# A change to a kernel

A Trainium2 kernel in raw Bass. Each change is traced through the code before it is run; then its result is given, and at the end why.

## The inputs

From the reference program:

~~~python
D_MODEL = 2048
BATCH = 1
SEQ = 256
DEPTH = 1
HG_HEADS = 16
HG_KDIM = 128
HG_VDIM = D_MODEL // HG_HEADS
HG_FDIM = HG_HEADS * HG_KDIM
HG_VWIDTH = HG_HEADS * HG_VDIM
HG_CHUNK = 64
MLA_HEADS = 16
Q_LORA = 512
KV_LORA = 512
QK_NOPE = 128
QK_ROPE = 64
V_DIM = 128
QK_DIM = QK_NOPE + QK_ROPE
ROPE_THETA = 10000.0
ATTN_BLOCK = 128
FF_MULT = 256
D_FF = ((8 * D_MODEL + 3 * FF_MULT - 1) // (3 * FF_MULT)) * FF_MULT
N_MOD = 6
EPS = 1e-6
IN_SIZES = (HG_FDIM, HG_FDIM, HG_VWIDTH, HG_VWIDTH,
            Q_LORA, KV_LORA, QK_ROPE,
            D_MODEL, D_MODEL)
IN_WIDTH = sum(IN_SIZES)
kernel_name = "hybrid_hgrn2_mla_swiglu_sandwich_adaln"
_drawn_inputs = setup_inputs
def setup_inputs(seed: int = 0) -> dict:
    key = jax.random.key(seed)
    ks = jax.random.split(key, 24)
    f32 = jnp.float32
    def nrm(k, shape, scale):
        return jax.random.normal(k, shape, f32) * scale
    def gain(k, shape):
        return 1.0 + 0.02 * jax.random.normal(k, shape, f32)
    L = DEPTH
    x = jax.random.normal(ks[0], (BATCH, SEQ, D_MODEL), f32)
    c = jax.random.normal(ks[1], (BATCH, D_MODEL), f32)
    offset = jax.random.randint(ks[2], (BATCH, 1), 0, 4096, dtype=jnp.int32)
    positions = (jnp.arange(SEQ, dtype=jnp.int32)[None, :] + offset).astype(jnp.int32)
    return {
        "x": x,
        "c": c,
        "positions": positions,
        "w_ada": nrm(ks[3], (L, D_MODEL, N_MOD * D_MODEL), 0.5 * D_MODEL ** -0.5),
        "b_ada": nrm(ks[4], (L, N_MOD * D_MODEL), 0.01),
        "g_pre_mix": gain(ks[5], (L, D_MODEL)),
        "w_in": nrm(ks[6], (L, D_MODEL, IN_WIDTH), D_MODEL ** -0.5),
        "lb_logits": nrm(ks[7], (DEPTH + 1, HG_FDIM), 0.1),
        "g_hg_out": gain(ks[8], (L, HG_VDIM)),
        "w_o_hg": nrm(ks[9], (L, HG_VWIDTH, D_MODEL), HG_VWIDTH ** -0.5),
        "g_q_lora": gain(ks[10], (L, Q_LORA)),
        "w_uq": nrm(ks[11], (L, Q_LORA, MLA_HEADS * QK_DIM), Q_LORA ** -0.5),
        "g_kv_lora": gain(ks[12], (L, KV_LORA)),
        "w_ukv": nrm(ks[13], (L, KV_LORA, MLA_HEADS * (QK_NOPE + V_DIM)), KV_LORA ** -0.5),
        "w_o_mla": nrm(ks[14], (L, MLA_HEADS * V_DIM, D_MODEL), (MLA_HEADS * V_DIM) ** -0.5),
        "w_out": nrm(ks[15], (L, D_MODEL, D_MODEL), D_MODEL ** -0.5),
        "g_post_mix": gain(ks[16], (L, D_MODEL)),
        "g_pre_ffn": gain(ks[17], (L, D_MODEL)),
        "w_gate_up": nrm(ks[18], (L, D_MODEL, 2 * D_FF), D_MODEL ** -0.5),
        "w_down": nrm(ks[19], (L, D_FF, D_MODEL), D_FF ** -0.5),
        "g_post_ffn": gain(ks[20], (L, D_MODEL)),
    }
def setup_inputs(seed=0):
    import zlib
    import numpy as np
    out = dict(_drawn_inputs(seed))
    spreads = {}
    factors = {'b_ada': 3.388,
     'g_pre_mix': 7.182,
     'lb_logits': 8.0,
     'g_hg_out': 8.0,
     'g_q_lora': 8.0,
     'g_kv_lora': 8.0,
     'g_post_mix': 8.0,
     'g_pre_ffn': 21.473,
     'g_post_ffn': 34.071}
    for name, (base, spread) in spreads.items():
        noise = np.random.default_rng([zlib.crc32(name.encode()), seed]).standard_normal(out[name].shape)
        drawn = base * np.exp(spread * noise) if base else spread * noise
        out[name] = __import__('jax').numpy.asarray(drawn.astype(out[name].dtype))
    for name, factor in factors.items():
        out[name] = (out[name] * factor).astype(out[name].dtype)
    return out
~~~

## The kernel

This version passes the check below. Parts that the changes do not touch are left out, as marked.

~~~python
from contextlib import ExitStack
import concourse.bass as bass
from concourse import mybir
F32 = mybir.dt.float32
F32R = mybir.dt.float32r
I32 = mybir.dt.int32
ACT = mybir.ActivationFunctionType
ALU = mybir.AluOpType
AX = mybir.AxisListType
P = 128
TT = 2
T = TT * P
D = 2048
KD = D // P
NW = 512
KC = 2
GD = D // NW
CD = KD // KC
HPG = NW // P
NG = D // NW
ROPE = 64
HR = ROPE // 2
LORA = 512
CL = LORA // P // KC
CR = NW // P // KC
D_FF = 5632
NF = D_FF // NW
N_MOD = 6
EPS = 1e-6
SCALE = float(P + ROPE) ** -0.5
RING = 4
AHEAD = RING - 1
LEVELS = [64, 32, 16, 8, 4, 2, 1]
ADA_A = 3
TWO_PI_HI, TWO_PI_MID = 6.28125, 0.00193500518798828125
TWO_PI_LO = 6.283185307179586 - TWO_PI_HI - TWO_PI_MID
ROUND = 12582912.0
C_C, C_BADA = 0, KD
C_GPRE, C_GPOST, C_GPRE2, C_GPOST2 = (C_BADA + N_MOD * KD + KD * i for i in range(4))
C_GQ = C_GPOST2 + KD
C_GKV = C_GQ + LORA // P
C_LB = C_GKV + LORA // P
C_END = C_LB + 2 * KD
K_ID, K_NEG, K_ONE, K_GHG, K_FREQ = 0, P, 2 * P, 3 * P, 4 * P
K_POW = K_FREQ + HR
K_END = K_POW + TT * HPG
SH_M, SC_M, GA_M, SH_F, SC_F, GA_F = (i * KD for i in range(N_MOD))
class Place:
    def __init__(self, chunk, group, chunks=0, groups=0, i=0):
        self.chunk, self.group, self.chunks, self.groups, self.i = chunk, group, chunks, groups, i
    def slot(self, c):
        return (self.chunk + c) % RING
    def turn(self, c):
        return (self.chunk + c) // RING + self.i * (self.chunks // RING)
    def through(self, c):
        return self.i * self.chunks + (self.chunk + c + 1)
    def pair(self, g):
        return (self.group + g) % 2
    def starts(self, c):
        return self.chunks == 0 and self.chunk + c < RING
    def fresh(self, g):
        return self.groups == 0 and self.group + g < 2
    def freed(self, g):
        return self.i * (self.groups // 2) + (self.group + g) // 2
def build(nc, x, vectors, consts, masks, positions, ada0, ada1, w_c, w_kr, w_uqn, w_uqr, w_uk, w_uv, w_hf,
          w_hq, w_hi, w_hg, w_omla, w_ohg, w_ga, w_gb, w_out, w_gate, w_up, w_down, out):
    ctx = ExitStack()
    with ctx:
        def sb(name, shape, dt=F32):
            return ctx.enter_context(nc.sbuf_tensor(name, shape, dt))
        raw = sb("raw", [P, RING, KC * NW])
# ... lines 72 to 74 left out
        ada_acc = sb("ada_acc", [P, 2, NW])
        hT_hi = sb("hT_hi", [P, KD, T], F32R)
        hT_lo = sb("hT_lo", [P, KD, T], F32R)
        cT_hi = sb("cT_hi", [P, 2, LORA // P, T], F32R)
        cT_lo = sb("cT_lo", [P, 2, LORA // P, T], F32R)
        ya = sb("ya", [P, TT, D])
# ... lines 81 to 95 left out
        vec = sb("vec", [P, C_END])
# ... lines 97 to 100 left out
        mods = sb("mods", [P, N_MOD * KD])
# ... lines 102 to 104 left out
        csilu = sb("csilu", [P, KD])
# ... lines 106 to 112 left out
        PS = ctx.enter_context(nc.psum_tensor("PS", [P, 8, NW], F32))
        XA, XB = 4, 6
# ... lines 115 to 120 left out
        def differences(eng, L):
            d = dec[:, L % 2]
            if L == len(LEVELS):
                b = tiles(flat(bT))
                end = b[:, :, 0, P - 1:P].broadcast_to([P, HPG, P])
                return eng.tensor_tensor(tiles(d)[:, :, 0, :], end, b[:, :, 0, :], ALU.subtract)
            m = LEVELS[L]
            b, d = halves(flat(bT), m), halves(d, m)
            end = b[:, :, 0, m - 1:m].broadcast_to([P, HPG * P // m, m])
            eng.tensor_tensor(d[:, :, 1, :], b[:, :, 1, :], end, ALU.subtract)
            return eng.tensor_tensor(d[:, :, 0, :], end, b[:, :, 0, :], ALU.subtract)
        def diagonal(k):
            return (qT, kT)[k // (2 * HPG)][:, k % (2 * HPG)]
        def banks(b):
            return PS[:, b:b + 2, :]
        def by_tile(b):
            return PS[:, b:b + 2, :].rearrange("p b (i s) -> p (b i) s", s=P)
        def by_ktile(b):
            return PS[:, b:b + 2, :].rearrange("p b (k t) -> p (b k) t", t=T)
        def flat_banks(b):
            return PS[:, b:b + 2, :].rearrange("p b c -> p (b c)")
        def gates(j):
            return dec[:, j, :].rearrange("p (t c) -> p t c", t=TT)
        def pairs(t, kp):
            return t[:, 2 * kp:2 * kp + 2, :].rearrange("p k t -> p (k t)")
        def flat(t):
            return t[:].rearrange("p i s -> p (i s)")
        def tiles(f):
            return f.rearrange("p (h two s) -> p h two s", two=2, s=P)
        def halves(f, m):
            return f.rearrange("p (x two m) -> p x two m", two=2, m=m)
        sems = {}
        def sig(name):
            if name not in sems:
                sems[name] = ctx.enter_context(nc.semaphore(name))
            return sems[name]
        raw_loaded = [sig(f"raw_loaded{s}") for s in range(RING)]
        ada_loaded = [sig(f"ada_loaded{s}") for s in range(2)]
        pair_free = [sig("pair_free0"), sig("pair_free1")]
        hi_ready, lo_ready, multiplied = sig("hi_ready"), sig("lo_ready"), sig("multiplied")
        ADA0 = 2 * GD * CD
        QUARTERS = GD
        ADA_Q = ADA0 // QUARTERS
        W_Q = 2 * CD // QUARTERS
        KP_Q = KD // 2 // QUARTERS
        def ada_turns(pl, c):
            return (min(pl.turn(c) + 1, QUARTERS) if pl.chunks == 0 else QUARTERS) * (ADA_Q // RING)
        ADA_STEPS = 2 * GD * KD
        def freed_by(p, groups):
            return (groups - p + 1) // 2
        N_C = 2 * CD + 1
        A_UQ, A_UK, A_UR, A_UV = 0, CL, 2 * CL, 3 * CL
        A_HF = 4 * CL
        A_HQ, A_HI, A_HG = A_HF + CD, A_HF + 2 * CD, A_HF + 3 * CD
        A_OM = A_HF + 4 * CD
        A_OH = A_OM + GD * CR
        A_N = A_OH + GD * CR
        AG = 8 + 2 * GD
        B_GATE = N_C + NG * A_N
        G_GATE = 3 + NG * AG
        B_OUT, G_OUT = B_GATE + GD * 2 * CD, G_GATE + 2 * GD
        B_FF, G_FF = B_OUT + GD * CD, G_OUT + GD
        F_N = 2 * CD + GD * CR
        B_FF1, G_FF1 = B_FF + 2 * CD, G_FF + 2
        B_LAST, G_LAST = B_FF1 + (NF - 1) * F_N, G_FF1 + (NF - 1) * (2 + GD)
        def place_c():
            return Place(0, 0)
        def place_a(g):
            return Place(N_C, 3, A_N, AG, g)
        def place_gate(n):
            return Place(B_GATE, G_GATE, 2 * CD, 2, n)
        def place_out(n):
            return Place(B_OUT, G_OUT, 2 * CD, 2, n)
        def place_ff(n):
            return Place(B_FF1 - F_N, G_FF1 - (2 + GD), F_N, 2 + GD, n)
        ADA_GATE = NG * ADA_A
        ada_step = sig("ada_step")
        A_ADA, G_ADA = 3, 4
        DECAY = [31 + 3 * L // 2 for L in range(len(LEVELS) + 1)]
        LEAD = 2
        block = ctx.enter_context(nc.Block())
        @block.sync
        def _(sp):
            sp.dma_start(vec[:], vectors).then_inc(sig("vectors_loaded"), 16)
            sp.dma_start(pos[:], positions).then_inc(sig("positions_loaded"), 16)
            sp.dma_start(con[:], consts).then_inc(sig("constants_loaded"), 16)
            def load_ada0(c):
                sp.dma_start(raw[:, c % RING], ada0[c]).then_inc(raw_loaded[c % RING], 16)
            for c in range(RING):
                load_ada0(c)
            sp.dma_start(ya[:], x).then_inc(sig("x_loaded"), 16)
            sp.dma_start(msk[:], masks).then_inc(sig("masks_loaded"), 16)
            for n in range(QUARTERS):
                for c in range(0 if n else RING, ADA_Q):
                    if c < RING:
                        sp.wait_ge(lo_ready, (n - 1) * W_Q + c + 1)
                    else:
                        sp.wait_ge(ada_step, (n * ADA_Q + c - RING + 1) * KC)
                    load_ada0(n * ADA_Q + c)
                for c in range(W_Q):
                    sp.wait_ge(ada_step, ((n + 1) * ADA_Q - RING + c + 1) * KC)
                    sp.dma_start(raw[:, c], w_c[n * W_Q + c]).then_inc(raw_loaded[c], 16)
            def load(pl, c, src, width=NW):
                sp.wait_ge(lo_ready, pl.through(c) - RING)
                sp.dma_start(raw[:, pl.slot(c), 0:KC * width], src).then_inc(raw_loaded[pl.slot(c)], 16)
            def load_ada(group, a):
                sp.wait_ge(ada_step, group * KD + (ADA_STEPS + (a - 1) * KC))
                sp.dma_start(ada_raw[:, a % 2], ada1[group * CD + a]).then_inc(ada_loaded[a % 2], 16)
            load(place_c(), 2 * CD, w_kr)
            with sp.Fori(0, NG) as g:
# ... lines 231 to 247 left out
            with sp.Fori(0, GD // 2) as n:
                pl = place_out(n)
                for c in range(2 * CD):
                    load(pl, c, w_out[n * 2 + c // CD, c % CD])
            sp.wait_ge(sig("gated"), GD)
            sp.dma_start(yb[:], x).then_inc(sig("x_again"), 16)
            first = Place(B_FF, G_FF)
            for c in range(2 * CD):
# ... lines 256 to 267 left out
            for n in range(GD):
                sp.wait_ge(sig("x_final"), TT * (n + 1))
                sp.dma_start(out[:, :, n * NW:(n + 1) * NW], yb[:, :, n * NW:(n + 1) * NW])\
                  .then_inc(sig("stored"), 16)
            sp.wait_ge(sig("stored"), 16 * GD)
        @block.scalar
        def _(act):
            def high(pl, c, width=NW):
                act.wait_ge(raw_loaded[pl.slot(c)], (pl.turn(c) + ada_turns(pl, c) + 1) * 16)
                if not pl.starts(c):
                    act.wait_ge(multiplied, pl.through(c) - RING)
                w = KC * width
                nc.scalar.activation(whi[:, pl.slot(c), 0:w], raw[:, pl.slot(c), 0:w], ACT.Copy)\
                  .then_inc(hi_ready, 1)
            def from_pair(pl, g, c, dst, func=ACT.Copy, free=True, done=None):
                act.wait_ge(multiplied, pl.through(c))
                p = pl.pair(g)
                i = nc.scalar.activation(dst, banks(2 * p), func)
                i.then_inc(pair_free[p] if free else sig(done), 1)
            def square_sum(src, junk, to):
                return nc.scalar.activation(junk, src, ACT.Square, accum_out=to)
            act.wait_ge(sig("vectors_loaded"), 16)
            nc.scalar.activation(csilu[:], vec[:, C_C:C_C + KD], ACT.Sigmoid).then_inc(sig("c_sigmoid"), 1)
            act.wait_ge(sig("x_loaded"), 16)
            for tt in range(TT):
                if tt:
                    act.wait_ge(sig("x_squared"), tt)
                square_sum(ya[:, tt], all_dec, stat[:, tt:tt + 1]).then_inc(sig("x_squared"), 1)
            act.wait_ge(sig("lb_centred"), 2)
            nc.scalar.activation(lb[:, 1:3], lb[:, 1:3], ACT.Exp).then_inc(sig("lb_exp"), 1)
# ... lines 298 to 301 left out
            for tt in range(TT):
                nc.scalar.activation(ya[:, tt], ya[:, tt], ACT.Copy, scale=stat[:, tt:tt + 1])\
                  .then_inc(sig("x_scaled"), 1)
            for kp in range(KD // 2):
                act.wait_ge(sig("x_transposed"), kp + 1)
                nc.scalar.activation(xT[:, kp], PS[:, kp % 4, :], ACT.Copy).then_inc(sig("xT_copied"), 1)
            pl = place_c()
            for n in range(QUARTERS):
                for c in range(n * W_Q, (n + 1) * W_Q):
                    high(pl, c)
                for kp in range(n * KP_Q, (n + 1) * KP_Q):
                    act.wait_ge(sig("h_scaled"), kp + 1)
                    nc.scalar.activation(pairs(hT_hi, kp), xT[:, kp], ACT.Copy).then_inc(sig("h_high"), 1)
            high(pl, 2 * CD)
            for j, dst in enumerate((stage, side)):
# ... lines 317 to 332 left out
            with act.Fori(0, NG) as g:
                pl = place_a(g)
                def highs(a, b):
                    for c in range(a, b):
                        high(pl, c, NW // 2 if A_UR <= c < A_UV else NW)
# ... lines 338 to 392 left out
                for c in range(29, A_N + AHEAD):
                    highs(c, c + 1)
                    if c + 1 in DECAY:
                        L = DECAY.index(c + 1)
# ... lines 397 to 456 left out
            def hidden_high(n):
                act.wait_ge(sig("ff_transposed"), n)
                nc.scalar.activation(oT_hi[:], by_ktile(XA), ACT.Copy).then_inc(sig("ff_high"), 1)
# ... lines 460 to 489 left out
        def _(pool):
            def power(src, width, name, count=0):
                pool.wait_ge(sig(name + "_mean"), count + 1)
                nc.gpsimd.tensor_tensor(src, src, con[:, K_POW:K_POW + width], ALU.pow)\
                  .then_inc(sig(name + "_rsqrt"), 1)
            pool.wait_ge(sig("constants_loaded"), 16)
            power(stat[:, 0:TT], TT, "trunk")
            pool.wait_ge(sig("x_transposed"), KD // 2)
            nc.gpsimd.memset(ya[:], 0.0).then_inc(sig("sums_zeroed"), 1)
            for j in range(2):
                power(stat[:, 4 + 2 * j:6 + 2 * j], TT, "c", j)
            pool.wait_ge(sig("h_low"), KD // 2)
            nc.gpsimd.memset(yb[:], 0.0).then_inc(sig("sums_zeroed"), 1)
            with pool.Fori(0, NG) as g:
# ... lines 504 to 512 left out
            power(stat[:, 10:10 + TT], TT, "trunk", 2)
            nc.gpsimd.memset(ya[:], 0.0).then_inc(sig("sums_zeroed"), 1)
            power(stat[:, 12:12 + TT], TT, "trunk", 3)
        @block.tensor
        def _(pe):
            def multiply(pl, g, n, c0, a, b, hi, lo, width=NW, kt0=0):
                p = pl.pair(g)
                for c in range(a, b):
                    if c == 0 and not pl.fresh(g):
                        pe.wait_ge(pair_free[p], pl.freed(g))
                    pe.wait_ge(lo_ready, pl.through(c0 + c))
                    s = pl.slot(c0 + c)
                    for tt in range(TT):
                        for k in range(KC):
                            kt = kt0 + c * KC + k
                            tok = slice(tt * P, (tt + 1) * P)
                            cols = slice(k * width, (k + 1) * width)
                            o = PS[:, 2 * p + tt, 0:width]
                            start, stop = c == 0 and k == 0, c == n - 1 and k == KC - 1
                            nc.tensor.matmul(o, hi[:, kt, tok], whi[:, s, cols], start=start, stop=False)
                            nc.tensor.matmul(o, hi[:, kt, tok], wlo[:, s, cols], start=False, stop=False)
                            last = nc.tensor.matmul(o, lo[:, kt, tok], whi[:, s, cols], start=False, stop=stop)
                    last.then_inc(multiplied, 1)
            def transpose_group(src, bank):
                for h in range(HPG):
                    for tt in range(TT):
                        last = nc.tensor.transpose(PS[:, bank + h // 2, ((h % 2) * TT + tt) * P:][:, 0:P],
                                                   src[:, tt, h * P:(h + 1) * P], ident)
                return last
            def transpose_pair(src, kp, bank):
                for j in range(2):
                    for tt in range(TT):
                        k = 2 * kp + j
                        last = nc.tensor.transpose(PS[:, bank, (j * TT + tt) * P:][:, 0:P],
                                                   src[:, tt, k * P:(k + 1) * P], ident)
                return last
            def attend():
                for h in range(HPG):
                    cols = slice(h * P, (h + 1) * P)
                    nc.tensor.matmul(PS[:, XB, cols], pT[:, 2 * h], v[:, 0, cols], start=True, stop=True)
                    nc.tensor.matmul(PS[:, XB + 1, cols], pTx[:, h], v[:, 0, cols], start=True, stop=False)
                    last = nc.tensor.matmul(PS[:, XB + 1, cols], pT[:, 2 * h + 1], v[:, 1, cols],
                                            start=False, stop=True)
                return last
            def sum_rows(acc, bank, at=0):
                for j in range(NW // P):
                    last = nc.tensor.matmul(PS[:, bank, at + j:at + j + 1], acc[:, j * P:(j + 1) * P], ones[:, 0:1],
                                            start=True, stop=True)
                return last
            pe.wait_ge(sig("constants_loaded"), 16)
            pe.wait_ge(sig("x_scaled"), TT)
            for kp in range(KD // 2):
                if kp >= 4:
                    pe.wait_ge(sig("xT_copied"), kp - 3)
                transpose_pair(ya, kp, kp % 4).then_inc(sig("x_transposed"), 1)
            pl = place_c()
            pe.wait_ge(sig("xT_copied"), KD // 2)
            for n in range(QUARTERS):
                for q in range(2 * n, 2 * n + 2):
                    pe.wait_ge(ada_step, KD * (q + 1))
                    sum_rows(ada_acc[:, q % 2], XA, q * (NW // P)).then_inc(sig("ada0_summed"), 1)
                pe.wait_ge(sig("h_low"), (n + 1) * KP_Q)
                for j in range(2):
                    multiply(pl, j, CD, 2 * n + 2 * j, 2 * n, 2 * n + 2, hT_hi, hT_lo)
            pe.wait_ge(sig("c_normed"), TT)
            transpose_group(stage, XA).then_inc(sig("c_transposed"), 1)
            pe.wait_ge(pair_free[pl.pair(2)], pl.freed(2))
            pe.wait_ge(lo_ready, pl.through(2 * CD))
            for tt in range(TT):
                for k in range(KD):
                    o = PS[:, 2 * pl.pair(2) + tt, 0:ROPE]
                    tok, cols, s = slice(tt * P, (tt + 1) * P), slice(k * ROPE, (k + 1) * ROPE), pl.slot(2 * CD)
                    nc.tensor.matmul(o, hT_hi[:, k, tok], whi[:, s, cols], start=k == 0, stop=False)
# ... lines 586 to 588 left out
            pe.wait_ge(sig("c_normed"), 2 * TT)
            transpose_group(side, XB).then_inc(sig("c_transposed"), 1)
            pe.wait_ge(sig("kr_rotated"), 1)
            pe.wait_ge(sig("c_scaled"), 4)
# ... lines 593 to 596 left out
            with pe.Fori(0, NG) as g:
                pl = place_a(g)
                def hf(a, b):
                    multiply(pl, 4, CD, A_HF, a - A_HF, b - A_HF, hT_hi, hT_lo)
                def hq(a, b):
                    multiply(pl, 5, CD, A_HQ, a - A_HQ, b - A_HQ, hT_hi, hT_lo)
                def after_hq(c):
                    if c < A_HG:
                        multiply(pl, 6, CD, A_HI, c - A_HI, c + 1 - A_HI, hT_hi, hT_lo)
                    elif c < A_OM:
                        multiply(pl, 7, CD, A_HG, c - A_HG, c + 1 - A_HG, hT_hi, hT_lo)
                    else:
                        n, k = (c - A_OM) // CR, (c - A_OM) % CR
                        multiply(pl, 8 + n, CR, A_OM + n * CR, k, k + 1, attT_hi, attT_lo)
# ... lines 611 to 620 left out
                pe.wait_ge(pair_free[pl.pair(1)], pl.freed(1) + 1)
                transpose_group(side, XB).then_inc(sig("k_transposed"), 1)
                pe.wait_ge(sig("qT_copied"), g + 1)
                hf(9, 10)
# ... lines 625 to 641 left out
                last.then_inc(sig("scored"), 1)
                pe.wait_ge(ada_step, g * (ADA_A * KD) + (ADA_STEPS + KD))
                sum_rows(ada_acc[:, 0], XB + 1).then_inc(sig("ada_summed_a"), 1)
                hf(12, 16)
                hq(16, 17)
# ... lines 647 to 656 left out
                attend().then_inc(sig("att_summed"), 1)
                pe.wait_ge(ada_step, g * (ADA_A * KD) + (ADA_STEPS + 2 * KD))
                sum_rows(ada_acc[:, 1], XA).then_inc(sig("ada_summed_b"), 1)
                hq(20, 22)
                pe.wait_ge(sig("mods_b"), g + 1)
# ... lines 662 to 664 left out
                pe.wait_ge(pair_free[pl.pair(4)], pl.freed(4) + 1)
                transpose_group(stage, XB).then_inc(sig("hf_transposed"), 1)
                hq(23, 24)
                after_hq(24)
# ... lines 669 to 672 left out
                for c in range(26, A_OH):
# ... lines 674 to 681 left out
                    if c + 2 in DECAY[:-1]:
                        L = DECAY.index(c + 2)
# ... lines 684 to 695 left out
                    if c + 2 == DECAY[-1]:
                        L = len(LEVELS)
# ... lines 698 to 724 left out
            def spread_gain(which):
                pe.wait_ge(sig("gain_diagonal"), which * KD)
                for k in range(KD):
                    last = nc.tensor.matmul(PS[:, XA + k // 4, (k % 4) * P:][:, 0:P], ones,
                                            diagonal(k),
                                            start=True, stop=True)
                last.then_inc(sig("gain_spread"), 1)
            pe.wait_ge(sig("mods_d"), GD)
            spread_gain(1)
            for kp in range(KD // 2):
# ... lines 735 to 738 left out
                pe.wait_ge(sig("gated"), kp // 2 + 1)
                transpose_pair(ya, kp, XA + kp % 4).then_inc(sig("m_transposed"), 1)
            with pe.Fori(0, GD // 2) as n:
                pl = place_out(n)
# ... lines 743 to 763 left out
            def hidden_transposed(pl):
                pe.wait_ge(pair_free[pl.pair(-1)], pl.freed(-1) + 1)
                transpose_group(stage, XA).then_inc(sig("ff_transposed"), 1)
# ... lines 767 to 783 left out
        def _(dve):
            def low(pl, c, width=NW):
                dve.wait_ge(hi_ready, pl.through(c))
                w = KC * width
                s = pl.slot(c)
                nc.vector.tensor_tensor(wlo[:, s, 0:w], raw[:, s, 0:w], whi[:, s, 0:w].bitcast(F32), ALU.subtract)\
                  .then_inc(lo_ready, 1)
            def ada_chunk(group, a, j):
                dve.wait_ge(ada_loaded[a % 2], (group * (CD // 2) + (a // 2 + 1)) * 16)
                for k in range(KC):
# ... lines 794 to 797 left out
                    else:
                        dve.wait_ge(ada_step, group * KD + (ADA_STEPS + at))
                        last = nc.vector.scalar_tensor_tensor(
                            out=ada_acc[:, j], in0=part, scalar=csilu[:, at:at + 1], in1=ada_acc[:, j],
                            op0=ALU.mult, op1=ALU.add)
                    last.then_inc(ada_step, 1)
            def piece(group, name):
                at = group * (NW // P)
                nc.vector.tensor_tensor(mods[:, bass.ds(at + 2 * KD, NW // P)], PS[:, XA if name == "b" else XB + 1, 0:NW // P],
                                        vec[:, bass.ds(at + (C_BADA + 2 * KD), NW // P)], ALU.add)\
                  .then_inc(sig("mods_" + name), 1)
            dve.wait_ge(sig("vectors_loaded"), 16)
            dve.wait_ge(sig("c_sigmoid"), 1)
            nc.vector.tensor_tensor(csilu[:], csilu[:], vec[:, C_C:C_C + KD], ALU.mult).then_inc(sig("c_silu"), 1)
            l0, l1 = vec[:, C_LB:C_LB + KD], vec[:, C_LB + KD:C_LB + 2 * KD]
            nc.vector.tensor_tensor(lb[:, 0], l0, l1, ALU.max).then_inc(sig("lb_max"), 1)
# ... lines 814 to 821 left out
            for tt in range(TT):
                nc.vector.tensor_scalar(ang[:, tt * HR:(tt + 1) * HR], con[:, K_FREQ:K_FREQ + HR],
                                        posf[:, tt:tt + 1], None, ALU.mult).then_inc(sig("angle_step"), 1)
            dve.wait_ge(sig("angle_step"), 2)
            nc.vector.tensor_scalar(turns, ang, 1.0 / 6.283185307179586, ROUND, ALU.mult, ALU.add)\
              .then_inc(sig("angle_step"), 1)
            dve.wait_ge(sig("angle_step"), 3)
            nc.vector.tensor_scalar(turns, turns, -ROUND, None, ALU.add).then_inc(sig("angle_step"), 1)
            for i, part in enumerate((TWO_PI_HI, TWO_PI_MID, TWO_PI_LO)):
                dve.wait_ge(sig("angle_step"), 4 + i)
                nc.vector.scalar_tensor_tensor(out=ang, in0=turns, scalar=-part, in1=ang, op0=ALU.mult, op1=ALU.add)\
                  .then_inc(sig("angle_step"), 1)
            dve.wait_ge(sig("angle_step"), 7)
            nc.vector.tensor_scalar(ang, ang, 3.1415925, -3.1415925, ALU.min, ALU.max).then_inc(sig("angle_ready"), 1)
            def rsqrt_of(src, n, name, count=0, between=None):
                nc.vector.tensor_scalar(src, src, 1.0 / n, EPS, ALU.mult, ALU.add).then_inc(sig(name + "_mean"), 1)
                if between:
                    between()
                dve.wait_ge(sig(name + "_rsqrt"), count + 1)
            dve.wait_ge(sig("c_silu"), 1)
            def first_groups(n, j):
                q = 2 * n + j
                if n:
                    dve.wait_ge(sig("ada0_summed"), q - 1)
                for at in range(KD):
                    c, k = j * CD + at // KC, at % KC
                    part = raw[:, c % RING, k * NW:(k + 1) * NW]
                    if k == 0:
                        turn = n * (ADA_Q // RING + 1) + c // RING
                        dve.wait_ge(raw_loaded[c % RING], (turn + 1) * 16)
                    if at == 0:
                        last = nc.vector.tensor_scalar(ada_acc[:, j], part, csilu[:, 0:1], None, ALU.mult)
                    else:
                        dve.wait_ge(ada_step, q * KD + at)
                        last = nc.vector.scalar_tensor_tensor(
                            out=ada_acc[:, j], in0=part, scalar=csilu[:, at:at + 1], in1=ada_acc[:, j],
                            op0=ALU.mult, op1=ALU.add)
                    last.then_inc(ada_step, 1)
                    if q == 0 and at == 3 * KD // 4:
                        dve.wait_ge(sig("x_squared"), TT)
                        nc.vector.tensor_scalar(stat[:, 0:TT], stat[:, 0:TT], 1.0 / D, EPS, ALU.mult, ALU.add)\
                          .then_inc(sig("trunk_mean"), 1)
            def tables():
                dve.wait_ge(sig("sin_ready"), 2)
                nc.vector.tensor_tensor(cos[:], cos[:], cos[:], ALU.mult).then_inc(sig("cos_square"), 1)
                dve.wait_ge(sig("cos_square"), 1)
                nc.vector.tensor_scalar(cos[:], cos[:], -2.0, 1.0, ALU.mult, ALU.add).then_inc(sig("cos_ready"), 1)
                dve.wait_ge(sig("lb_exp"), 1)
                nc.vector.tensor_tensor(lb[:, 3], lb[:, 1], lb[:, 2], ALU.add).then_inc(sig("lb_step"), 1)
                dve.wait_ge(sig("lb_step"), 1)
                nc.vector.reciprocal(lb[:, 3], lb[:, 3]).then_inc(sig("lb_step"), 1)
                dve.wait_ge(sig("lb_step"), 2)
                nc.vector.tensor_tensor(lb[:, 1], lb[:, 1], lb[:, 3], ALU.mult).then_inc(sig("lb_step"), 1)
                dve.wait_ge(sig("lb_step"), 3)
                nc.vector.tensor_scalar(lb[:, 2], lb[:, 1], -1.0, 1.0, ALU.mult, ALU.add).then_inc(sig("lb_step"), 1)
                nc.vector.tensor_scalar(lb[:, 3], lb[:, 1], 1.0, -1.0, ALU.mult, ALU.add).then_inc(sig("lb_step"), 1)
            pl = place_c()
            for n in range(QUARTERS):
                for j in range(2):
                    first_groups(n, j)
                    if n == 0 and j == 0:
                        tables()
                for c in range(n * W_Q, (n + 1) * W_Q):
                    low(pl, c)
                w = NW // P
                dve.wait_ge(sig("ada0_summed"), 2 * (n + 1))
                nc.vector.tensor_tensor(
                    mods[:, 0:2 * KD].rearrange("p (a k) -> p a k", a=2)[:, :, n * w:(n + 1) * w],
                    PS[:, XA, 2 * n * w:2 * (n + 1) * w].rearrange("p (a k) -> p a k", a=2),
                    vec[:, C_BADA:C_BADA + 2 * KD].rearrange("p (a k) -> p a k", a=2)[:, :, n * w:(n + 1) * w],
                    ALU.add).then_inc(sig("mods0"), 1)
                dve.wait_ge(sig("mods0"), n + 1)
                nc.vector.scalar_tensor_tensor(
                    out=scale_h[:, n * w:(n + 1) * w], in0=mods[:, SC_M + n * w:SC_M + (n + 1) * w], scalar=1.0,
                    in1=vec[:, C_GPRE + n * w:C_GPRE + (n + 1) * w], op0=ALU.add, op1=ALU.mult)\
                  .then_inc(sig("scale_h_ready"), 1)
                dve.wait_ge(sig("scale_h_ready"), n + 1)
                for kp in range(n * KP_Q, (n + 1) * KP_Q):
                    dve.wait_ge(sig("xT_copied"), kp + 1)
                    for j in range(2):
                        k = 2 * kp + j
# ... lines 903 to 906 left out
                for kp in range(n * KP_Q, (n + 1) * KP_Q):
                    dve.wait_ge(sig("h_high"), kp + 1)
                    nc.vector.tensor_tensor(pairs(hT_lo, kp), xT[:, kp], pairs(hT_hi, kp).bitcast(F32),
                                            ALU.subtract).then_inc(sig("h_low"), 1)
            def normed(j, src):
                dve.wait_ge(sig("c_squared"), 2 * (j + 1))
                rsqrt_of(stat[:, 4 + 2 * j:6 + 2 * j], LORA, "c", j)
                for tt in range(TT):
                    nc.vector.tensor_scalar(src[:, tt], src[:, tt], stat[:, 4 + 2 * j + tt:5 + 2 * j + tt], None,
                                            ALU.mult).then_inc(sig("c_normed"), 1)
            def gained(j):
                dve.wait_ge(sig("c_transposed"), j + 1)
                for k in range(LORA // P):
                    gain = vec[:, C_GQ + j * (LORA // P) + k:][:, 0:1]
                    nc.vector.tensor_scalar(zT[:, j, k * T:(k + 1) * T], by_ktile(XA if j == 0 else XB)[:, k], gain,
                                            None, ALU.mult).then_inc(sig("c_scaled"), 1)
            def compressed_low(j):
                dve.wait_ge(sig("c_high"), j + 1)
                nc.vector.tensor_tensor(cT_lo[:, j].rearrange("p k t -> p (k t)"), zT[:, j],
                                        cT_hi[:, j].rearrange("p k t -> p (k t)").bitcast(F32),
                                        ALU.subtract).then_inc(sig("c_low"), 1)
            def rotate(src, dst, parts, heads, free, done, count):
# ... lines 929 to 938 left out
                nc.vector.tensor_tensor(dst[:, :, :, 0:HR], pr[0], pr[1], ALU.subtract)
                nc.vector.tensor_tensor(dst[:, :, :, HR:ROPE], pr[2], pr[3], ALU.add).then_inc(sig(done), 1)
            def add_pair(pl, g, c, dst):
                dve.wait_ge(multiplied, pl.through(c))
                p = pl.pair(g)
                nc.vector.tensor_tensor(dst, dst, banks(2 * p), ALU.add).then_inc(pair_free[p], 1)
            low(pl, 2 * CD)
            normed(0, stage)
# ... lines 947 to 958 left out
            with dve.Fori(0, NG) as g:
                pl = place_a(g)
                def steps(a, b):
                    for c in range(a, b):
                        low(pl, c, NW // 2 if A_UR <= c < A_UV else NW)
                        i = c - A_ADA
                        if 0 <= i < ADA_A * CD:
                            j = i // CD
                            if i == 2 * CD:
                                dve.wait_ge(sig("ada_summed_a"), g + 1)
                            ada_chunk(g * ADA_A + j, i % CD, j % 2)
# ... lines 970 to 976 left out
                nc.vector.tensor_tensor(prob[:, :, 0:3:2, :], by_tile(XA).rearrange("p (h two) s -> p h two s", two=2),
                                        con[:, K_NEG:K_NEG + P].unsqueeze(1).unsqueeze(1).broadcast_to([P, HPG, 2, P]),
                                        ALU.add).then_inc(sig("scores_masked"), 1)
                dve.wait_ge(sig("scores_masked"), g + 1)
                nc.vector.tensor_reduce(stat[:, 16:16 + HPG], prob[:, :, 0, :], AX.X, ALU.max)
# ... lines 982 to 1026 left out
                def merge(L):
                    m = LEVELS[L]
                    dve.wait_ge(sig("masks_loaded"), 16)
                    dve.wait_ge(sig(f"level{L}_scored"), g + 1)
                    dve.wait_ge(sig(f"level{L - 1}_merged" if L else "self_merged"), g + 1)
                    shape = [P, 2 * HPG, P // (2 * m), m]
                    o = pT[:].rearrange("p i (x two m) -> p i x two m", two=2, m=m)[:, :, :, 1, :]
                    mask = msk[:, L * 64:(L + 1) * 64].rearrange("p (x m) -> p x m", m=m)
                    nc.vector.copy_predicated(o, mask.unsqueeze(1).broadcast_to(shape),
                                              PS[:, XA + L % 4, :].rearrange("p (i x m) -> p i x m", i=2 * HPG, m=m))\
                      .then_inc(sig(f"level{L}_merged"), 1)
# ... lines 1038 to 1081 left out
            def make_gain(which, c_gain, piece_at):
                nc.vector.tensor_tensor(gain_y[:], vec[:, c_gain:c_gain + KD], mods[:, piece_at:piece_at + KD],
                                        ALU.mult).then_inc(sig("gain_ready"), 1)
                dve.wait_ge(sig("gain_ready"), which)
                for k in range(KD):
                    nc.vector.tensor_scalar(diagonal(k), ident, gain_y[:, k:k + 1], None, ALU.mult)\
                      .then_inc(sig("gain_diagonal"), 1)
# ... lines 1089 to 1131 left out
            def reciprocal_rms(at, count, between=None):
                nc.vector.tensor_reduce(stat[:, at:at + TT], sums[:], AX.X, ALU.add)\
                  .then_inc(sig("squares_summed"), 1)
                dve.wait_ge(sig("squares_summed"), 1 if count == 1 else 2)
                rsqrt_of(stat[:, at:at + TT], D, "trunk", count, between)
# ... lines 1137 to 1150 left out
            def h2_low(kp):
                dve.wait_ge(sig("h2_high"), kp + 1)
                nc.vector.tensor_tensor(pairs(hT_lo, kp), dec[:, kp % 2, 0:NW], pairs(hT_hi, kp).bitcast(F32),
                                        ALU.subtract).then_inc(sig("h2_low"), 1)
# ... lines 1155 to 1169 left out
            def hidden(pl):
                dve.wait_ge(multiplied, pl.through(-1))
                p = pl.pair(-1)
                nc.vector.tensor_tensor(stage[:], stage[:], banks(2 * p), ALU.mult).then_inc(pair_free[p], 1)
            def hidden_low(n):
                dve.wait_ge(sig("ff_high"), n)
                nc.vector.tensor_tensor(oT_lo[:], by_ktile(XA), oT_hi[:].bitcast(F32), ALU.subtract)\
                  .then_inc(sig("ff_low"), 1)
            def silu_gate(pl, n):
                dve.wait_ge(sig("ff_sigmoid"), n)
                p = pl.pair(0)
                nc.vector.tensor_tensor(stage[:], stage[:], banks(2 * p), ALU.mult).then_inc(pair_free[p], 1)
# ... lines 1182 to 1203 left out
            def add_out(j):
                dve.wait_ge(multiplied, pl.through(j * CR + CR - 1))
                cols = slice(j * NW, (j + 1) * NW)
                p = pl.pair(j)
                nc.vector.tensor_tensor(ya[:, :, cols], ya[:, :, cols], banks(2 * p), ALU.add)\
                  .then_inc(pair_free[p], 1)
                dve.wait_ge(pair_free[p], pl.freed(j) + 1)
            def gain_out(j):
                cols = slice(j * NW, (j + 1) * NW)
                dve.wait_ge(sig("y2_squared"), (j + 1) * TT)
                nc.vector.tensor_tensor(ya[:, :, cols], ya[:, :, cols], PS[:, XA + j, :].unsqueeze(1)
                                        .broadcast_to([P, TT, NW]), ALU.mult).then_inc(sig("y2_gained"), 1)
# ... lines 1216 to 1229 left out
            for n in range(GD):
                cols = slice(n * NW, (n + 1) * NW)
                dve.wait_ge(sig("y2_gained"), n + 1)
                for tt in range(TT):
                    nc.vector.scalar_tensor_tensor(out=yb[:, tt, cols], in0=ya[:, tt, cols],
                                                   scalar=stat[:, 12 + tt:13 + tt], in1=yb[:, tt, cols],
                                                   op0=ALU.mult, op1=ALU.add).then_inc(sig("x_final"), 1)
def _by_columns(w, width=NW):
    k, n = w.shape
    return w.reshape(k // (KC * P), KC, P, n // width, width).transpose(3, 0, 2, 1, 4)\
            .reshape(n // width, k // (KC * P), P, KC * width)
def _by_rows(w):
    k, n = w.shape
    return w.reshape(k // NW, CR, KC, P, n // NW, NW).transpose(0, 4, 1, 3, 2, 5)\
            .reshape(k // NW, n // NW, CR, P, KC * NW)
def _columns(a):
    return a.reshape(-1, P).T
def kernel(x, c, positions, w_ada, b_ada, g_pre_mix, w_in, lb_logits, g_hg_out, w_o_hg, g_q_lora, w_uq,
# ... lines 1248 to 1271 left out
    w_in, w_ada, w_uq, w_ukv, w_gate_up = w_in[0], w_ada[0], w_uq[0], w_ukv[0], w_gate_up[0]
    heads = D // P
    uq = w_uq.reshape(LORA, heads, P + ROPE)
    ukv = w_ukv.reshape(LORA, heads, 2 * P)
    ada = _by_columns(w_ada)
    at = 4 * D
    host = {
        "x": x[0].reshape(TT, P, D).transpose(1, 0, 2),
        "vectors": vectors, "consts": consts, "masks": masks, "positions": positions[0].reshape(TT, P).T,
        "ada0": ada[:2 * GD].reshape(2, GD, CD, P, KC * NW).transpose(1, 0, 2, 3, 4).reshape(-1, P, KC * NW), "ada1": ada[2 * GD:].reshape(-1, P, KC * NW),
        "w_c": _by_columns(w_in[:, at:at + 2 * LORA]).reshape(2, GD, CD // GD, P, KC * NW)
                           .transpose(1, 0, 2, 3, 4).reshape(-1, P, KC * NW),
        "w_kr": w_in[:, at + 2 * LORA:at + 2 * LORA + ROPE].reshape(KD, P, ROPE).transpose(1, 0, 2).reshape(P, KD * ROPE),
        "w_uqn": _by_columns(uq[:, :, :P].reshape(LORA, -1)),
        "w_uqr": _by_columns(uq[:, :, P:].reshape(LORA, -1), NW // 2),
        "w_uk": _by_columns(ukv[:, :, :P].reshape(LORA, -1)),
        "w_uv": _by_columns(ukv[:, :, P:].reshape(LORA, -1)),
        "w_hf": _by_columns(w_in[:, D:2 * D]), "w_hq": _by_columns(w_in[:, :D]),
        "w_hi": _by_columns(w_in[:, 2 * D:3 * D]), "w_hg": _by_columns(w_in[:, 3 * D:4 * D]),
# ... lines 1291 to 1298 left out
    for name, a in host.items():
        a = np.ascontiguousarray(a)
        arrays["in_" + name] = a
        args.append(nc.dram_tensor("in_" + name, a.shape, mybir.dt.from_np(a.dtype), kind="ExternalInput").ap())
    args.append(nc.dram_tensor("out", (P, TT, D), F32, kind="ExternalOutput").ap())
# ... lines 1304 to 1307 left out
~~~

## The check

Each version is built for the chip and then run in the instruction-level simulator with its race detector on. The run must end, and the outputs must be finite and agree with the reference within bounds. A version can fail by a data race, a semaphore race, a deadlock, NaN or inf, wrong values, a read of memory that it has not written, or a refusal by the build. The simulator fills memory that was never written with NaN and refuses most reads of bytes that still belong to an earlier tile.

## Change 1, to the kernel above

~~~diff
--- before.py
+++ after.py
@@ -165,7 +165,7 @@
         KP_Q = KD // 2 // QUARTERS
         def ada_turns(pl, c):
             return (min(pl.turn(c) + 1, QUARTERS) if pl.chunks == 0 else QUARTERS) * (ADA_Q // RING)
-        ADA_STEPS = 2 * GD * KD
+        ADA_STEPS = GD * KD
         def freed_by(p, groups):
             return (groups - p + 1) // 2
         N_C = 2 * CD + 1
@@ -206,6 +206,11 @@
             sp.dma_start(con[:], consts).then_inc(sig("constants_loaded"), 16)
             def load_ada0(c):
                 sp.dma_start(raw[:, c % RING], ada0[c]).then_inc(raw_loaded[c % RING], 16)
+            def ada0_used(n, c):
+                if c % 2 == 0:
+                    sp.wait_ge(ada_step, n * KD + (c // 2 + 1) * KC)
+                else:
+                    sp.wait_ge(sig("ada_multiplied"), n * CD + c // 2 + 1)
             for c in range(RING):
                 load_ada0(c)
             sp.dma_start(ya[:], x).then_inc(sig("x_loaded"), 16)
@@ -215,10 +220,10 @@
                     if c < RING:
                         sp.wait_ge(lo_ready, (n - 1) * W_Q + c + 1)
                     else:
-                        sp.wait_ge(ada_step, (n * ADA_Q + c - RING + 1) * KC)
+                        ada0_used(n, c - RING)
                     load_ada0(n * ADA_Q + c)
                 for c in range(W_Q):
-                    sp.wait_ge(ada_step, ((n + 1) * ADA_Q - RING + c + 1) * KC)
+                    ada0_used(n, ADA_Q - RING + c)
                     sp.dma_start(raw[:, c], w_c[n * W_Q + c]).then_inc(raw_loaded[c], 16)
             def load(pl, c, src, width=NW):
                 sp.wait_ge(lo_ready, pl.through(c) - RING)
@@ -560,20 +565,36 @@
                                             start=True, stop=True)
                 return last
             pe.wait_ge(sig("constants_loaded"), 16)
-            pe.wait_ge(sig("x_scaled"), TT)
-            for kp in range(KD // 2):
-                if kp >= 4:
-                    pe.wait_ge(sig("xT_copied"), kp - 3)
-                transpose_pair(ya, kp, kp % 4).then_inc(sig("x_transposed"), 1)
             pl = place_c()
-            pe.wait_ge(sig("xT_copied"), KD // 2)
+            def quarter_chunk(n, i):
+                pe.wait_ge(sig("h_low"), (n + 1) * KP_Q)
+                j, c = divmod(i, 2)
+                multiply(pl, j, CD, 2 * n + 2 * j, 2 * n + c, 2 * n + c + 1, hT_hi, hT_lo)
+            pe.wait_ge(sig("c_silu"), 1)
             for n in range(QUARTERS):
-                for q in range(2 * n, 2 * n + 2):
-                    pe.wait_ge(ada_step, KD * (q + 1))
-                    sum_rows(ada_acc[:, q % 2], XA, q * (NW // P)).then_inc(sig("ada0_summed"), 1)
-                pe.wait_ge(sig("h_low"), (n + 1) * KP_Q)
-                for j in range(2):
-                    multiply(pl, j, CD, 2 * n + 2 * j, 2 * n, 2 * n + 2, hT_hi, hT_lo)
+                for c in range(CD):
+                    at = 2 * c + 1
+                    pe.wait_ge(raw_loaded[at % RING], (n * (ADA_Q // RING + 1) + at // RING + 1) * 16)
+                    for k in range(KC):
+                        for i in range(NW // P):
+                            last = nc.tensor.matmul(PS[:, XA + i, 2 * P + n:2 * P + n + 1],
+                                                    raw[:, at % RING, k * NW + i * P:k * NW + (i + 1) * P],
+                                                    csilu[:, c * KC + k:c * KC + k + 1],
+                                                    start=c == 0 and k == 0, stop=c == CD - 1 and k == KC - 1)
+                    last.then_inc(sig("ada_multiplied"), 1)
+                    if n == 0 and c == CD - 3:
+                        pe.wait_ge(sig("x_scaled"), TT)
+                        for kp in range(KD // 2):
+                            if kp >= 4:
+                                pe.wait_ge(sig("xT_copied"), kp - 3)
+                            transpose_pair(ya, kp, kp % 4).then_inc(sig("x_transposed"), 1)
+                        pe.wait_ge(sig("xT_copied"), KD // 2)
+                    if n and c % 2:
+                        quarter_chunk(n - 1, c // 2)
+                pe.wait_ge(ada_step, KD * (n + 1))
+                sum_rows(ada_acc[:, n % 2], XA, n * (NW // P)).then_inc(sig("ada0_summed"), 1)
+            for i in range(W_Q):
+                quarter_chunk(QUARTERS - 1, i)
             pe.wait_ge(sig("c_normed"), TT)
             transpose_group(stage, XA).then_inc(sig("c_transposed"), 1)
             pe.wait_ge(pair_free[pl.pair(2)], pl.freed(2))
@@ -839,25 +860,23 @@
                     between()
                 dve.wait_ge(sig(name + "_rsqrt"), count + 1)
             dve.wait_ge(sig("c_silu"), 1)
-            def first_groups(n, j):
-                q = 2 * n + j
-                if n:
-                    dve.wait_ge(sig("ada0_summed"), q - 1)
+            def first_group(n):
+                if n >= 2:
+                    dve.wait_ge(sig("ada0_summed"), n - 1)
+                acc = ada_acc[:, n % 2]
                 for at in range(KD):
-                    c, k = j * CD + at // KC, at % KC
+                    c, k = 2 * (at // KC), at % KC
                     part = raw[:, c % RING, k * NW:(k + 1) * NW]
                     if k == 0:
-                        turn = n * (ADA_Q // RING + 1) + c // RING
-                        dve.wait_ge(raw_loaded[c % RING], (turn + 1) * 16)
+                        dve.wait_ge(raw_loaded[c % RING], (n * (ADA_Q // RING + 1) + c // RING + 1) * 16)
                     if at == 0:
-                        last = nc.vector.tensor_scalar(ada_acc[:, j], part, csilu[:, 0:1], None, ALU.mult)
+                        last = nc.vector.tensor_scalar(acc, part, csilu[:, 0:1], None, ALU.mult)
                     else:
-                        dve.wait_ge(ada_step, q * KD + at)
+                        dve.wait_ge(ada_step, n * KD + at)
                         last = nc.vector.scalar_tensor_tensor(
-                            out=ada_acc[:, j], in0=part, scalar=csilu[:, at:at + 1], in1=ada_acc[:, j],
-                            op0=ALU.mult, op1=ALU.add)
+                            out=acc, in0=part, scalar=csilu[:, at:at + 1], in1=acc, op0=ALU.mult, op1=ALU.add)
                     last.then_inc(ada_step, 1)
-                    if q == 0 and at == 3 * KD // 4:
+                    if n == 0 and at == 6:
                         dve.wait_ge(sig("x_squared"), TT)
                         nc.vector.tensor_scalar(stat[:, 0:TT], stat[:, 0:TT], 1.0 / D, EPS, ALU.mult, ALU.add)\
                           .then_inc(sig("trunk_mean"), 1)
@@ -877,19 +896,19 @@
                 nc.vector.tensor_scalar(lb[:, 3], lb[:, 1], 1.0, -1.0, ALU.mult, ALU.add).then_inc(sig("lb_step"), 1)
             pl = place_c()
             for n in range(QUARTERS):
-                for j in range(2):
-                    first_groups(n, j)
-                    if n == 0 and j == 0:
-                        tables()
+                first_group(n)
+                if n == 0:
+                    tables()
                 for c in range(n * W_Q, (n + 1) * W_Q):
                     low(pl, c)
                 w = NW // P
-                dve.wait_ge(sig("ada0_summed"), 2 * (n + 1))
-                nc.vector.tensor_tensor(
-                    mods[:, 0:2 * KD].rearrange("p (a k) -> p a k", a=2)[:, :, n * w:(n + 1) * w],
-                    PS[:, XA, 2 * n * w:2 * (n + 1) * w].rearrange("p (a k) -> p a k", a=2),
-                    vec[:, C_BADA:C_BADA + 2 * KD].rearrange("p (a k) -> p a k", a=2)[:, :, n * w:(n + 1) * w],
-                    ALU.add).then_inc(sig("mods0"), 1)
+                dve.wait_ge(sig("ada0_summed"), n + 1)
+                nc.vector.tensor_tensor(mods[:, SH_M + n * w:SH_M + (n + 1) * w], PS[:, XA, n * w:(n + 1) * w],
+                                        vec[:, C_BADA + SH_M + n * w:C_BADA + SH_M + (n + 1) * w], ALU.add)
+                dve.wait_ge(sig("ada_multiplied"), (n + 1) * CD)
+                nc.vector.tensor_tensor(mods[:, SC_M + n * w:SC_M + (n + 1) * w], PS[:, XA:XA + w, 2 * P + n],
+                                        vec[:, C_BADA + SC_M + n * w:C_BADA + SC_M + (n + 1) * w], ALU.add)\
+                  .then_inc(sig("mods0"), 1)
                 dve.wait_ge(sig("mods0"), n + 1)
                 nc.vector.scalar_tensor_tensor(
                     out=scale_h[:, n * w:(n + 1) * w], in0=mods[:, SC_M + n * w:SC_M + (n + 1) * w], scalar=1.0,
@@ -1278,7 +1297,7 @@
     host = {
         "x": x[0].reshape(TT, P, D).transpose(1, 0, 2),
         "vectors": vectors, "consts": consts, "masks": masks, "positions": positions[0].reshape(TT, P).T,
-        "ada0": ada[:2 * GD].reshape(2, GD, CD, P, KC * NW).transpose(1, 0, 2, 3, 4).reshape(-1, P, KC * NW), "ada1": ada[2 * GD:].reshape(-1, P, KC * NW),
+        "ada0": ada[:2 * GD].reshape(2, GD, CD, P, KC * NW).transpose(1, 2, 0, 3, 4).reshape(-1, P, KC * NW), "ada1": ada[2 * GD:].reshape(-1, P, KC * NW),
         "w_c": _by_columns(w_in[:, at:at + 2 * LORA]).reshape(2, GD, CD // GD, P, KC * NW)
                            .transpose(1, 0, 2, 3, 4).reshape(-1, P, KC * NW),
         "w_kr": w_in[:, at + 2 * LORA:at + 2 * LORA + ROPE].reshape(KD, P, ROPE).transpose(1, 0, 2).reshape(P, KD * ROPE),
~~~

### Trace

1. Hunks in order.
 - `ADA_STEPS` goes from 128 to GD*KD = 64.
 - SP gains `ada0_used`, which waits on `ada_step` for even chunks and on the new semaphore `ada_multiplied` for odd ones. It guards the refills of `raw` slots and the `w_c` loads.
 - PE: odd ada0 chunks are multiplied from `raw` with `csilu` into `PS[:, XA + i, 2*P + n]`, banks 4 to 7. The x transposes (banks 0 to 3) move to n = 0, c = 5. Quarter n-1's `multiply` calls are interleaved. One `sum_rows` per quarter writes bank 4.
 - DVE: `first_group(n)` uses even chunks and `ada_acc[:, n % 2]`; `trunk_mean` comes at at = 6.
 - DVE: `mods` is read by two ops, from bank 4 columns 4n..4n+3 and from banks 4..7 column 256+n.
 - Host: `ada0` is ordered (quarter, CD, 2).

2. Are the chunk and column indices right? CD = 8, ADA_Q = 16, W_Q = 4, KP_Q = 2. The host puts chunk n*16 + 2c + j, with j = 0 shift and j = 1 scale. DVE takes c = 2*(at//2): 0, ..., 14, with `csilu[:, at]`. PE takes at = 2c+1: 1, ..., 15, with `csilu` column 2c+k. The output of block i on partition m is the sum over p of raw[p, i*128+m]*csilu[p], which is mods element SC_M + 4n + i. The DVE source `PS[:, 4:8, 256+n]` is [128, 4], as is its destination. The values agree.

3. Can a raw slot be refilled too early? For n = 0, chunk 4 waits `ada_step` 2 and chunk 5 waits `ada_multiplied` 1. Chunk 15 waits for used 11: multiplied 6. The `w_c` loads wait for used 12 to 15: steps 14 and 16, multiplied 7 and 8. For n = 2, chunk 5 waits multiplied 17. The first four chunks of a later quarter wait `lo_ready` (n-1)*4+c+1. Each refill follows its last reader. PE waits raw_loaded[1] at 1, 2, 3, 4 times 16 for at = 1, 5, 9, 13, then 6*16 for n = 1; four ada loads and one w_c load make 5 per quarter, so the count matches. `ada_turns` still counts 4 per quarter.

4. Does the moved transpose block deadlock? PE stops after multiplied 6 for `x_scaled`. That needs `trunk_mean`, issued by DVE at at = 6, so chunk 6, whose load needs `ada_step` 4; chunk 5 before it on SP needs multiplied 1. Both are available. ACT then copies xT and PE continues. The left-out ACT lines before `x_scaled` are not traced.

5. Does the interleave deadlock? In n = 1, PE does two ada chunks and then waits h_low 2. DVE gives it after `ada0_summed` 1 and `ada_multiplied` 8, both already posted. ACT's high(4) needs multiplied 1, given by `quarter_chunk(0, 0)`; high(7) needs 4, given at c = 7. In the last quarter high(12..15) needs 9..12, given by `quarter_chunk(2, ...)`, and the tail loop does chunks 12 to 15. The chunk index is 4n+2j+c as before. No cycle appears.

6. Accumulator reuse: `first_group(2)` writes `ada_acc[:, 0]` after `ada0_summed` 1, whose matmuls read that buffer. `first_group(3)` waits for 2. The later `ada_chunk` starts follow `ada0_summed` 4; its bounds shift with ADA_STEPS = 4*16, which equals the new count of increments. Left-out parts of `ada_chunk` are not guessed at.

7. Written bits. The group in banks 4 to 7 opens at c = 0, k = 0 and ends at c = 7, k = 1. Between these, PE writes only banks 0 to 3 (`kp % 4`, and pairs 0 and 1). `sum_rows` with start=True in bank 4 comes after the close. Clearing leaves data in place, so no partial sum is lost. The operands are fp32 from SBUF, stationary 128x128, moving 128x1, output in PSUM: legal. `csilu` is covered by `c_silu` 1.

8. Is the first mods op, without an increment, ordered with its reader? The Trainium skill's Vector page says ScalarE and VectorE queues are not made safe by the DRAIN for a same-engine read after write, but one intervening DVE op or a semaphore removes it. The second op on the strict FIFO carries `mods0`, and DVE waits on it before any use, so the first op lies behind both. That closes.

9. Who holds banks 4 to 7 while DVE reads them? After `ada0_summed` n+1, DVE reads `PS[:, XA, n * w:(n + 1) * w]` and then `PS[:, XA:XA + w, 2 * P + n]`. What stops PE from writing those banks for quarter n+1? After `sum_rows` of n = 0, PE's next instruction is `pe.wait_ge(raw_loaded[at % RING], ...)` with at = 1, value 96, then matmuls with start into banks 4..7, column 257. That load was issued after `sp.wait_ge(lo_ready, (n - 1) * W_Q + c + 1)` = 2, which is DVE's low(1). On DVE, low(1) stands before low(2), low(3) and both mods reads. So the chain into PE's write starts ahead of the reads and nothing on it follows them.

10. Is there another edge? The second ada chunk (at = 3) waits for a load behind `lo_ready` 4, still before the reads. The first PE wait that follows the reads is h_low 2 in `quarter_chunk(0, 0)`, after 16 matmuls of new ada work. `mods0` is never waited on by PE in the printed lines. The removed code had `ada_step, KD * (q + 1)` in front of every next write to bank 4, and those steps followed DVE's reads; the odd chunks have lost that edge. The same gap occurs at n = 1 to 2 (`lo_ready` 6) and n = 2 to 3 (`lo_ready` 10).

11. Does it matter that the columns differ (0..3 and 256 against 257)? The PSUM page of the Trainium skill says a TensorE write and a VectorE read of one bank and quadrant collide whatever the columns, and that the guard must be by bank. All four quadrants are involved. The DMA behind `lo_ready` 2 takes about two microseconds plus transfer while DVE does two more lows, so an actual overlap in time is not certain, but no semaphore orders the pair. A check by bytes alone would not see it.

12. Values, slots, counts and progress hold. The one fault is in steps 9 to 11: PE's next-quarter matmuls in banks 4..7 against DVE's mods reads, unordered on the same banks. It is missing on every schedule as an ordering, first met between quarters 0 and 1. The forecast is a data race by PSUM bank; what remains for a pass is a detector that compares only bytes or only actual overlap.

Verdict before the run: it fails with a data race (chance of passing: 40 in 100).

### Result

The version failed with a data race.

~~~text
PsumBankConflict: PSUM bank conflict (core 0): PE WRITE(PS) and the earlier DVE READ(PS) both use PSUM bank 4, partitions 0-31, and nothing orders them: the earlier instruction is DVE instruction #43 and engine PE is only synchronized with DVE instructions through #39.
Prior Instruction I-5887 : DVE TensorTensor wait:S[ada_multiplied]>=8 out=[dt.float32@mods_set+16:[[96, 128], [1, 4]]] in=[dt.float32@PS_set+2304:[[4096, 128], [512, 4]], dt.float32@vec_set+32:[[216, 128], [1, 4]]] op=AluOpType.add  update:S[mods0]++1
Current Instruction I-2699 :  PE Matmult wait:S[raw_loaded1]>=96 out=[dt.float32@PS_set+2305:[[4096, 128], [1, 1]]] in=[dt.float32@csilu_set:[[16, 128], [1, 1]], dt.float32@raw_set+1024:[[4096, 128], [1, 128]]] start_tensor_calc=True stop_tensor_calc=False tile_size=(128, 128) tile_position=(0, 0) 
~~~

## Trying a fix

Step 9 found this. The message's DVE instruction #43, which waits `ada_multiplied` >= 8, is the `mods` read at column 256. PE's write at column 257 of bank 4 waits only for `raw_loaded1` >= 96, which orders DVE through #39. PE needs `mods0` n before reopening banks 4 to 7.

~~~diff
--- before.py
+++ after.py
@@ -573,4 +573,6 @@
             pe.wait_ge(sig("c_silu"), 1)
             for n in range(QUARTERS):
+                if n:
+                    pe.wait_ge(sig("mods0"), n)
                 for c in range(CD):
                     at = 2 * c + 1
~~~

The n-th `mods0` increment comes with the second read, behind the first in DVE's queue, so all three quarter boundaries are covered. The new risk is a cycle. The `mods0` n increment needs `ada0_summed` n, `ada_multiplied` 8n and `low` up to chunk 4n-1, whose `high` needs `multiplied` 4n-4; PE has issued all of these before the new wait. A second fault in left-out lines remains possible. Chance of passing: 88 in 100.

The patched version passed the check.

The run confirms that `mods0` n, waited before quarter n's first matmul, orders the accesses and ends without deadlock; it was not run on a chip. The patch cures the fault at all three quarter boundaries. It gives up the start of the next quarter's odd chunks, two of which could be multiplied before `h_low` held PE, beside DVE's `low` calls and `mods` reads.

## Why change 1 failed

The deciding rule, from the PSUM page of the Trainium skill, goes by bank and quadrant, not by column. Before the change, `pe.wait_ge(sig("h_low"), (n + 1) * KP_Q)` also stood between the sums of one quarter and the next write to bank 4, and it follows DVE's read of `mods` values.

On a chip. The program would be exposed too: the same page has overlapping accesses raise `PSUM_COLLISION` and corrupt reads. Whether they overlap in time was not run.

The trace in hindsight. Steps 9 and 10 decided it and hold: the `lo_ready` 2 edge stops at low(1), and 16 matmuls (2 chunks, 2 `k`, 4 `i`) precede the `h_low` 2 wait. Step 11 gave the bank rule.

The result settles the doubt in step 12: the detector orders by bank, without byte overlap. The pass of the patched version, which keeps the interleave and the same columns, also supports the progress, slot and value findings of steps 2 to 6 in simulation. Step 4 left ACT's unprinted lines before `x_scaled` open, and step 6 left parts of `ada_chunk` open.

To carry over. When matmuls of a next round move ahead of the wait that used to separate rounds, trace the chain into their first PSUM write and check that it follows the other engine's last access, read or write, to the same bank and quadrant, even in other columns.
